# A change to a kernel

A Trainium2 kernel in raw Bass. Each change is traced through the code before it is run; then its result is given, and at the end why.

## The inputs

From the reference program:

~~~python
D_MODEL = 1024
BATCH = 1
SEQ = 512
DEPTH = 1
DEC_BATCH = 1
DEC_SEQ = 1024
PAST_LEN = 128
HEAD_DIM = 64
N_HEADS = D_MODEL // HEAD_DIM
A_HEADS = N_HEADS // 2
A_KV_HEADS = 2
A_GROUP = A_HEADS // A_KV_HEADS
A_RADIUS = 128
B_HEADS = N_HEADS - A_HEADS
B_DILATIONS = ((128, 1), (512, 4), (2048, 16))
A_WIDTH = A_HEADS * HEAD_DIM
A_KV_WIDTH = A_KV_HEADS * HEAD_DIM
B_WIDTH = B_HEADS * HEAD_DIM
MIX_WIDTH = A_WIDTH + B_WIDTH
IN_WIDTH = A_WIDTH + 2 * A_KV_WIDTH + 3 * B_WIDTH
N_EXPERTS = 16
N_GROUPS = 4
EXPERTS_PER_GROUP = N_EXPERTS // N_GROUPS
TOP_K = 2
D_EXPERT = 256
D_SHARED = 256
DEEPNORM_ALPHA = (2 * DEPTH) ** 0.25
DEEPNORM_BETA = (8 * DEPTH) ** -0.25
LN_EPS = 1e-5
RMS_EPS = 1e-6
kernel_name = "hybrid_bidir_window_dilated_moe_encoder"
_drawn_inputs = setup_inputs
def setup_inputs(seed: int = 0) -> dict:
    key = jax.random.key(seed)
    ks = jax.random.split(key, 22)
    nrm = jax.random.normal
    f32 = jnp.float32
    col_scale = jnp.concatenate([
        jnp.ones((A_WIDTH + A_KV_WIDTH,), f32),
        jnp.full((A_KV_WIDTH,), DEEPNORM_BETA, f32),
        jnp.ones((2 * B_WIDTH,), f32),
        jnp.full((B_WIDTH,), DEEPNORM_BETA, f32)])
    return {
        "x_prompt": nrm(ks[0], (BATCH, SEQ, D_MODEL), f32),
        "x_sample": nrm(ks[1], (DEC_BATCH, DEC_SEQ, D_MODEL), f32),
        "w_in": nrm(ks[2], (DEPTH, D_MODEL, IN_WIDTH), f32) * D_MODEL ** -0.5 * col_scale,
        "sink_a": nrm(ks[3], (DEPTH, A_HEADS), f32),
        "norm_a": 1.0 + 0.02 * nrm(ks[4], (DEPTH, A_WIDTH), f32),
        "norm_b": 1.0 + 0.02 * nrm(ks[5], (DEPTH, B_WIDTH), f32),
        "w_out": nrm(ks[6], (DEPTH, MIX_WIDTH, D_MODEL), f32) * MIX_WIDTH ** -0.5 * DEEPNORM_BETA,
        "ln1_g": 1.0 + 0.02 * nrm(ks[7], (DEPTH, D_MODEL), f32),
        "ln1_b": 0.02 * nrm(ks[8], (DEPTH, D_MODEL), f32),
        "w_router": nrm(ks[9], (D_MODEL, N_EXPERTS), f32) * D_MODEL ** -0.5,
        "router_bias": 0.01 * nrm(ks[10], (N_EXPERTS,), f32),
        "w_gate": nrm(ks[11], (DEPTH, N_EXPERTS, D_MODEL, D_EXPERT), f32) * D_MODEL ** -0.5,
        "w_up": nrm(ks[12], (DEPTH, N_EXPERTS, D_MODEL, D_EXPERT), f32) * D_MODEL ** -0.5,
        "w_down": nrm(ks[13], (DEPTH, N_EXPERTS, D_EXPERT, D_MODEL), f32) * D_EXPERT ** -0.5 * DEEPNORM_BETA,
        "ws_gate": nrm(ks[14], (DEPTH, D_MODEL, D_SHARED), f32) * D_MODEL ** -0.5,
        "ws_up": nrm(ks[15], (DEPTH, D_MODEL, D_SHARED), f32) * D_MODEL ** -0.5,
        "ws_down": nrm(ks[16], (DEPTH, D_SHARED, D_MODEL), f32) * D_SHARED ** -0.5 * DEEPNORM_BETA,
        "ln2_g": 1.0 + 0.02 * nrm(ks[17], (DEPTH, D_MODEL), f32),
        "ln2_b": 0.02 * nrm(ks[18], (DEPTH, D_MODEL), f32),
    }
def setup_inputs(seed=0):
    import zlib
    import numpy as np
    out = dict(_drawn_inputs(seed))
    spreads = {}
    factors = {}
    for name, (base, spread) in spreads.items():
        noise = np.random.default_rng([zlib.crc32(name.encode()), seed]).standard_normal(out[name].shape)
        drawn = base * np.exp(spread * noise) if base else spread * noise
        out[name] = __import__('jax').numpy.asarray(drawn.astype(out[name].dtype))
    for name, factor in factors.items():
        out[name] = (out[name] * factor).astype(out[name].dtype)
    return out
~~~

## The kernel

This version passes the check below. Parts that the changes do not touch are left out, as marked.

~~~python
import numpy as np
import concourse.bass as bass
from concourse import mybir
from contextlib import ExitStack
FP32 = mybir.dt.float32
FP32R = mybir.dt.float32r
I32 = mybir.dt.int32
U32 = mybir.dt.uint32
ALU = mybir.AluOpType
ACT = mybir.ActivationFunctionType
AX = mybir.AxisListType
P = 128
D = 1024
KD = D // P
SEQS = ((0, 512), (512, 1024))
TOKENS = 1536
TILES = TOKENS // P
HD = 64
PAIRS = 4
OW = HD + 2
NE = 16
NGRP = 4
DE = 256
ALPHA = 2.0 ** 0.25
LN_EPS = 1e-5
# ... lines 26 to 28 left out
ST = 256
EARLY = 3
LATE = TOKENS // ST - EARLY
SLOT_TILES = (2 * TOKENS + NE * (ST - 1)) // ST // 2 * 2 + 2
MIN_PAIRS = 2 * TOKENS // ST // 2
COLS = SLOT_TILES * 2
# ... lines 35 to 37 left out
GT = 512
# ... lines 39 to 43 left out
OT_UNIT = 55
# ... lines 45 to 52 stand in the diff
    slopes = np.exp2(-8.0 * h / 16).astype(np.float32)
    p = np.arange(P)[:, None]
    hd8 = np.float32(8.0)
    def table(step, ok, slope, mult=None):
        t = -slope * np.abs(step).astype(np.float32)
# ... lines 58 to 68 left out
    tab_2 = np.stack([np.stack([table(4 * rel_2, mult2 > 0, slopes[1::2][2 * i + half], mult2)
                                for half in range(2)], 1) for i in range(PAIRS)])
    row = np.zeros((P, 512), np.float32)
    row[:, 0:128] = np.eye(P)
# ... lines 73 to 80 stand in the diff
                  tab_a, tab_1, tab_2, const, out):
# ... lines 82 to 88 stand in the diff
            return ctx.enter_context(nc.sbuf_tensor(name, list(shape), I32))
        def cut(tensor):
            at = [0]
            def take(*dims):
                n = int(np.prod(dims))
                v = tensor[:, at[0]:at[0] + n]
                at[0] += n
                assert at[0] <= tensor.shape[1], (tensor.name, at[0])
                if len(dims) == 2:
                    v = v.rearrange("p (a b) -> p a b", b=dims[1])
                if len(dims) == 3:
                    v = v.rearrange("p (a b c) -> p a b c", b=dims[1], c=dims[2])
                return v
# ... lines 102 to 112 stand in the diff
        rbias = take(NE)
        nsink = take(8)
# ... lines 115 to 120 stand in the diff
        gcol = take(2)
# ... lines 122 to 131 stand in the diff
        def whole(t, w):
# ... lines 133 to 135 left out
        RAW = 2 * D + KD * D
        with ExitStack() as phase:
# ... lines 138 to 171 left out
            zeros = take(256)
        with ExitStack() as phase:
# ... lines 174 to 179 left out
            with ExitStack() as part:
                part.enter_context(nc.sbuf_tensor("oT0_space", [P, OT0], FP32))
# ... lines 182 to 207 left out
        with ExitStack() as phase:
            phase.enter_context(nc.sbuf_tensor("xg2_space", [P, RAW + 8 * D], FP32))
            xg2 = split_pair(phase, "xgT2", KD * 2 * P)
        d_work = ctx.enter_context(nc.sbuf_tensor("d_work", [P, RAW + TILES * D], FP32))
        take, _ = cut(d_work)
        slab = take(2, D)
# ... lines 214 to 217 left out
        base = take(TILES, D)
        with ExitStack() as phase:
# ... lines 220 to 231 left out
            den = take(TILES)
# ... lines 233 to 236 left out
            cmpj = take(SLOT_TILES, NE)
            ej = take(SLOT_TILES)
# ... lines 239 to 244 stand in the diff
        h_hi, h_lo = split_pair(ctx, "hT", 2 * 512)
# ... lines 246 to 253 stand in the diff
        move(2048)
# ... lines 255 to 259 left out
        zsum, minus_mean, mean_32, zvar, rstd2 = (tri[:, TILES * c:TILES * c + TILES] for c in range(5))
        bank = [ctx.enter_context(nc.psum_tensor(f"bank{b}", [P, 512], FP32)) for b in range(8)]
        names = """id_loaded c_loaded x_ld0 x_ld1 xt_made xts_ready
            v_made v_ready vb_st0 vb_st1 proj_made proj_hi proj_ready dup_done dup_q ta_loaded t1_loaded t2_loaded
            v1_loaded v2_loaded qk_made biased exp_done pT_made pT_ready pv_made o_ready  steps_begun steps_late zeros_ready y_zeroed
            o_st0 o_st1 o_st2 wo_loaded wr_loaded ln1_loaded
            wv_ld0 wv_ld1 wv_ld2 wv_ld3 wv_ld4 wv_ld5 wv_ld6 wv_ld7 wv_hi wv_made xs_hi wraw_ld wq_hi wq_lo wo_hi wo_lo
# ... lines 267 to 277 stand in the diff
        for g in range(3):
            s0, L = SEQS[g > 0]
            for half in range(2):
                hp = slice(HD * half, HD * half + HD)
# ... lines 282 to 289 left out
        for g in range(3):
            s0, L = SEQS[g > 0]
            nb = L // P
            for half in range(2):
                hp = slice(HD * half, HD * half + HD)
                for t in range(4):
# ... lines 296 to 299 left out
                    rows = [(64 if m in (0, nb) else P) for m in (j, j + 1)]
# ... lines 301 to 314 left out
        BLOCKS = [(0, g) for g in range(3)] + [(k, g) for g in range(3) for k in (1, 2)]
# ... lines 316 to 324 left out
        PLAN = proj_plan([(0, 5), (6, 11), (12, 17), (18, 24), (25, 31), (33, 41), (42, 51), (52, 61), (62, 71)])
        PLAN_LAST = proj_plan([(0, 5), (6, 10), (11, 16), (17, 24), (25, 33), (35, 46)])
# ... lines 327 to 329 left out
        def splits(last):
            end = group_end(PLAN_LAST if last else PLAN)
# ... lines 332 to 336 left out
        LATE0 = EARLY + 6
# ... lines 338 to 345 left out
        def _(sp):
# ... lines 347 to 353 left out
            def wait(sem, value):
                sp.wait_ge(S[sem], value)
                if not isinstance(value, int):
                    sp.sem_inc(S["steps_begun"], 1)
# ... lines 358 to 399 left out
            def dup(n, what, g, slot, keys):
                wait("proj_ready", n + 1)
                cols = slice(GT * g, GT * g + GT)
                for half in range(2):
                    rows = slice(HD * half, HD * half + HD)
# ... lines 405 to 448 left out
            def store_o(b, i):
                kind, g = BLOCKS[b]
                wait("o_ready", i * 18 + 2 * b + 2)
                rows = o_d[GT * g:GT * g + GT, bass.ds(i * (2 * OW) + 2 * PAIRS * kind * OW, 2 * OW)]
                rows = rows.rearrange("(s r) e -> s r e", r=4) if kind == 2 else rows.rearrange("(t p) e -> p t e", p=P)
                sp.dma_start(rows, ost[b % 3].rearrange("p t h e -> p t (h e)")).then_inc(o_st[b % 3], 16)
# ... lines 455 to 467 stand in the diff
                else:
                    wait("qk_made", i * UNITS + 1)
                    dup(GROUPS * i + (PRE - 1), "q", 1, 1, None)
                load_v1(i)
                load_v2(i)
# ... lines 473 to 484 stand in the diff
                    sp.wait_ge(S["proj_made"], PRE + GROUPS * i + 3)
# ... lines 486 to 488 left out
                    sp.dma_start(raw_o[:, 4:8, :], w_out[512:1024].rearrange("(k p) n -> p k n", p=P))\
# ... lines 490 to 503 stand in the diff
                    store_o(3, i)
                    dup_pair(4, i)
                    store_o(4, i)
# ... lines 507 to 520 stand in the diff
                store_o(5, i)
# ... lines 522 to 530 left out
                if not last:
                    wait("qk_made", i * UNITS + 56)
                    dup_pair(7, i)
                store_o(7, i)
                if not last:
                    wait("biased", i * UNITS + 72)
# ... lines 537 to 545 left out
            wait("o_ready", 18 * PAIRS)
            sp.wait_ge(S["pT_ready"], UNITS * PAIRS)
            sp.dma_start(xr[:, 0, :], x_t[0]).then_inc(xr_ld[0], 16)
            def load_raw_gu(gate_w, up_w):
                sp.dma_start(raw_gu[:, :, 0:DE], gate_w.rearrange("(k p) f -> p k f", p=P)).then_inc(S["wg_ld"], 16)
                sp.dma_start(raw_gu[:, :, DE:2 * DE], up_w.rearrange("(k p) f -> p k f", p=P))\
                  .then_inc(S["wg_ld"], 16)
            def load_raw_d(w):
                sp.dma_start(raw_d, w.rearrange("(k p) n -> p k n", p=P)).then_inc(S["wd_ld"], 16)
# ... lines 555 to 577 left out
            x1_two = x1_d.rearrange("(q h p) d -> q p h d", h=2, p=P)
            for q in range(EARLY):
                for h in range(2):
                    sp.wait_ge(S[f"x1_st{h}"], 16 * (q + 1))
                if q == 1:
                    sp.wait_ge(S["op_made"], TILES)
# ... lines 584 to 592 stand in the diff
            load_raw_gu(w_gate[first], w_up[first])
            sp.wait_ge(S["table_ready"], 1)
            more = sp.value_load(more_i[0:1, 0:1], min_val=MIN_PAIRS - 2, max_val=SLOT_TILES // 2 - 2)
            def load_d(j):
                e = sp.value_load(ej_i[0:1, bass.ds(j, 1)], min_val=0, max_val=NE - 1)
                sp.wait_ge(S["wd_lo"], j * 4 + 4)
                load_raw_d(w_down[e])
            def load_gu(j):
                e = sp.value_load(ej_i[0:1, bass.ds(j, 1)], min_val=0, max_val=NE - 1)
                sp.wait_ge(S["wg_lo"], j * KD + KD)
                load_raw_gu(w_gate[e], w_up[e])
            with sp.Fori(0, more * 2 + 3) as j:
                load_gu(j + 1)
                load_d(j)
            wait("wg_lo", (more * 2 + 5) * KD)
# ... lines 608 to 615 stand in the diff
            load_late(0)
            load_d(more * 2 + 3)
            load_late(1)
            wait("wd_lo", more * 8 + 20)
            load_raw_d(ws_down)
            for n in range(2, LATE):
                load_late(n)
# ... lines 623 to 628 stand in the diff
                sp.dma_start(out_t[t], ob[:, t % 2, :]).then_inc(out_st[t % 2], 16)
# ... lines 630 to 632 left out
        def _(pe):
# ... lines 634 to 691 left out
            def qk(u, i, last):
                kind, half, q_hi, q_lo, k, n, tab, v = kinds[u]
# ... lines 694 to 702 left out
            def pT(u, i, last):
                kind, half, q_hi, q_lo, k, n, tab, v = kinds[u]
# ... lines 705 to 919 left out
            for t in range(TILES):
                rest = TILES - t
# ... lines 922 to 924 left out
            last.then_inc(S["cum_made"], 1)
            dgu(2, 0, 2)
            ddn(1, 1, 0, 1)
            pe.wait_ge(S["id_need"], 1)
# ... lines 929 to 932 left out
            last.then_inc(S["idm_made"], 1)
# ... lines 934 to 940 left out
            more = pe.value_load(more_i[0:1, 0:1], min_val=MIN_PAIRS - 2, max_val=SLOT_TILES // 2 - 2)
# ... lines 942 to 947 left out
            end = more * 2 + (EARLY + 4 + LATE - 1)
# ... lines 949 to 951 left out
        def _(act):
            def copy(o, i):
                return nc.scalar.activation(o, i, ACT.Copy)
            def two_banks(dst, banks, sem):
# ... lines 956 to 963 stand in the diff
                dst = xT[:, t // 4, 0, :, P * (t % 4):P * (t % 4) + P]
# ... lines 965 to 1028 left out
            def pair(i, last):
                end = group_end(PLAN_LAST if last else PLAN)
# ... lines 1031 to 1060 left out
            def squares(t, s, junk=bank[7][:]):
                act.wait_ge(S["merged"], t + 1)
                for h in range(2):
                    last = nc.scalar.activation(junk, om_of(t, s)[:, 512 * h:512 * h + 512], ACT.Square,
                                                scale=512 ** -0.5, accum_out=ssq[:, s, h:h + 1])
# ... lines 1066 to 1094 left out
            def xg_high(q, half, n, banks=bank[2:4]):
                act.wait_ge(S["xgT_made"], 2 * q + half + 1)
# ... lines 1097 to 1112 left out
            def gu_high(n_k, k, w):
                nc.scalar.activation(w[0][:, bass.ds(k * 512, 512)], raw_gu.rearrange("p k f -> p (k f)")
                                     [:, bass.ds(k * 512, 512)], ACT.Copy).then_inc(S["wg_hi"], 1)
# ... lines 1116 to 1120 left out
            act.wait_ge(S["o_ready"], 18 * PAIRS)
# ... lines 1122 to 1128 stand in the diff
            with act.Fori(0, TILES // 2 - 3) as i:
                for s in range(2):
                    c_step(2 * i + 4 + s, s, lambda d: True)
# ... lines 1132 to 1138 stand in the diff
                    act.wait_ge(S["idm_made"], 1)
                    act.wait_ge(S["table_ready"], 1)
                act.wait_ge(S["gx_made"], q - 1)
                for k in range(KD):
                    gu_high(0, k, w_gu[gu_slot(s, n)])
            def dn_split(q, n):
                if n == 0:
                    act.wait_ge(S["wd_ld"], 16)
                    act.wait_ge(S["res_done"], TILES)
                else:
                    act.wait_ge(S["wd_ld"], (q - (EARLY - 2)) * 16)
                    act.wait_ge(S["dx_made"], 2 * q)
                flat = raw_d.rearrange("p k n -> p (k n)")
                for c in range(4):
                    copy(wd_hi[:, 512 * c:512 * c + 512], flat[:, 512 * c:512 * c + 512]).then_inc(S["wd_hi"], 1)
            def y_rows(q, half):
# ... lines 1155 to 1180 stand in the diff
                    gu_split(q + 1, 1 - s, n + 1)
# ... lines 1182 to 1184 left out
                    x1t(TILES - 1, banks=bank[5:7])
# ... lines 1186 to 1200 stand in the diff
                    xg_high(q + 1, 0, n + 1)
                if n == LATE0:
# ... lines 1203 to 1205 left out
                if n == 0:
                    lg(TILES - 1)
# ... lines 1208 to 1217 stand in the diff
                if not last and not soon and n != EARLY - 1:
# ... lines 1219 to 1225 left out
                elif not last and not soon:
                    xg_high(q + 1, 1, n + 1)
                if EARLY <= n - 1 < LATE0 - 1:
# ... lines 1229 to 1235 stand in the diff
                nc.scalar.activation(minus_mean[:, c], zsum[:, c], ACT.Copy, scale=-1.0 / D)
                nc.scalar.activation(mean_32[:, c], zsum[:, c], ACT.Copy, scale=-1.0 / D / 32)
                act.drain()
                nc.scalar.activation(zjunk, base[:, t, :], ACT.Square, scale=1.0 / 32,
                                     bias=mean_32[:, c], accum_out=zvar[:, c]).then_inc(S["z_var"], 1)
# ... lines 1241 to 1248 left out
            more = act.value_load(more_i[0:1, 0:1], min_val=MIN_PAIRS - 2, max_val=SLOT_TILES // 2 - 2)
            with act.Fori(0, more) as i:
                d_step(2 * i + (EARLY + 3), 0, EARLY + 3)
                d_step(2 * i + (EARLY + 4), 1, EARLY + 4)
# ... lines 1253 to 1265 stand in the diff
            def xt(t):
# ... lines 1267 to 1296 left out
            def bias(u, i, last):
                kind, half, q_hi, q_lo, k, n, tab, v = kinds[u]
# ... lines 1299 to 1304 left out
                V.tensor_tensor_reduce(out=prob[:, u % 2, 0:n], in0=bank[u % 2][:, 0:n], in1=tab,
                                       scale=-(HD ** -0.5), scalar=BIG, op0=ALU.add, op1=ALU.min,
# ... lines 1307 to 1323 left out
            def pair(i, last):
                end = group_end(PLAN_LAST if last else PLAN)
# ... lines 1326 to 1458 left out
            def gu_split(q, s, n):
                flat = raw_gu.rearrange("p k f -> p (k f)")
                w_hi, w_lo = w_gu[gu_slot(s, n)]
                for k in range(KD):
                    w = slice(512 * k, 512 * k + 512)
                    dve.wait_ge(S["wg_hi"], (q - (EARLY - 1)) * KD + (k + 1))
                    V.tensor_tensor(w_lo[:, w], flat[:, w], plain(w_hi[:, w]), ALU.subtract)\
                     .then_inc(S["wg_lo"], 1)
            def dn_split(q, n):
                flat = raw_d.rearrange("p k n -> p (k n)")
                for c in range(4):
                    w = slice(512 * c, 512 * c + 512)
                    dve.wait_ge(S["wd_hi"], c + 1 if n == 0 else (q - (EARLY - 1)) * 4 + (c + 1))
                    V.tensor_tensor(wd_lo[:, w], flat[:, w], plain(wd_hi[:, w]), ALU.subtract)\
# ... lines 1473 to 1484 stand in the diff
                V.tensor_tensor(hx[:, s, :], sg[:, s, :], bank[1][:], ALU.mult).then_inc(S["hx_made"], 1)
            def h_low(q, s):
# ... lines 1487 to 1497 stand in the diff
                if n > LATE0 + 1:
                    add_shared(q - 2, EARLY + n - 2 - LATE0, 1)
                if EARLY <= n - 1 <= LATE0:
# ... lines 1501 to 1514 stand in the diff
                gated(q, s)
                if not last and not soon:
                    xg_low(q + 1, 0, n + 1)
# ... lines 1518 to 1523 stand in the diff
                n = val.shape[1] * val.shape[2] // 4
                v4, c4, r4_ = (a.rearrange("p t e -> p (t e)").rearrange("p (n f) -> p n f", f=4)
                               for a in (val, tmp, rk))
                V.tensor_copy(r4_, start.unsqueeze(1).to_broadcast([P, n, 4]))
# ... lines 1528 to 1548 left out
            def route_groups():
# ... lines 1550 to 1556 left out
                V.scalar_tensor_tensor(flat(msk[:, 0:TILES, :]).rearrange("p (n f) -> p n f", f=4),
                                       flat(grank).unsqueeze(2).to_broadcast([P, TILES * NGRP, 4]), 0.5,
                                       flat(rank).rearrange("p (n f) -> p n f", f=4),
                                       ALU.is_lt, ALU.mult).then_inc(S["cum_need"], 1)
                dve.drain()
                V.tensor_tensor(flat(msc), flat(msk[:, 0:TILES, :]), flat(score), ALU.mult)
                dve.drain()
# ... lines 1564 to 1569 stand in the diff
                V.tensor_copy(slot, bank[2][:, 0:TILES * NE].rearrange("p (t e) -> p t e", e=NE))\
                 .then_inc(S["cum_read"], 1)
                dve.drain()
                V.tensor_scalar(ntil_i[:], ntil_i[:], ST.bit_length() - 1, None, ALU.arith_shift_right)
# ... lines 1574 to 1587 left out
                V.tensor_scalar(ej_i[:], ej, float(NE - 1), None, ALU.min).then_inc(S["ej_ready"], 1)
# ... lines 1589 to 1610 left out
            def route_tables():
# ... lines 1612 to 1619 left out
                for h in range(2):
                    last = V.tensor_tensor(oneB[:, h::2, 0, :], oneB[:, h::2, 0, :],
                                           token_id.unsqueeze(2).to_broadcast([P, TILES, COLS]), ALU.mult)
# ... lines 1623 to 1630 stand in the diff
                    dve.wait_ge(S["ln2_loaded"], 32)
                dve.wait_ge(S["z_rstd"], t + 1)
                if t > 1:
                    dve.wait_ge(out_st[s], t // 2 * 16)
                dve.drain()
                V.scalar_tensor_tensor(zb, base[:, t, :], minus_mean[:, t:t + 1], ln2g, ALU.add, ALU.mult)
                dve.drain()
                V.scalar_tensor_tensor(ob[:, s, :], zb, rstd2[:, t:t + 1], ln2b, ALU.mult, ALU.add)\
                 .then_inc(S["fin_ready"], 1)
# ... lines 1640 to 1670 left out
            more = dve.value_load(more_i[0:1, 0:1], min_val=MIN_PAIRS - 2, max_val=SLOT_TILES // 2 - 2)
# ... lines 1672 to 1674 left out
            d_step(more * 2 + (EARLY + 3), 0, EARLY + 5)
            for n in range(LATE):
# ... lines 1677 to 1690 stand in the diff
            G = nc.gpsimd
            def rsqrt(dst, src, eps):
                G.tensor_tensor(dst, src, eps.to_broadcast([P, dst.shape[1]]), ALU.add)
                pool.drain()
                return G.tensor_tensor(dst, dst, minus_half.to_broadcast([P, dst.shape[1]]), ALU.pow)
            def c_step(t, s, ok, k=None):
# ... lines 1697 to 1699 left out
                if ok(-1):
                    pool.wait_ge(S["ln_var"], t)
                    rsqrt(rstd[:, 1 - s, :], mv[:, 1 - s, 1:2], eps_ln).then_inc(S["ln_rstd"], 1)
                if k is not None:
                    pool.wait_ge(S["wg_hi"], k + 1)
                    w = bass.ds(k * 512, 512)
                    G.tensor_tensor(gu1[1][:, w], raw_gu.rearrange("p k f -> p (k f)")[:, w],
                                    plain(gu1[0][:, w]), ALU.subtract).then_inc(S["wg_lo"], 1)
# ... lines 1708 to 1713 left out
                c_step(t, t % 2, lambda d, t=t: 0 <= t + d < TILES)
# ... lines 1715 to 1724 stand in the diff
                for h in range(2):
                    G.indirect_dma_start(out=xg[:, h, :], out_offset=None, in_=x1_d,
                                         in_offset=bass.IndirectOffsetOnAxis(ap=idc[:, h:h + 1].bitcast(U32),
                                                                             axis=0)).then_inc(S["g_ld"], 16)
# ... lines 1729 to 1780 stand in the diff
def kernel(**inputs):
# ... lines 1782 to 1800 left out
~~~

## The check

Each version is built for the chip and then run in the instruction-level simulator with its race detector on. The run must end, and the outputs must be finite and agree with the reference within bounds. A version can fail by a data race, a semaphore race, a deadlock, NaN or inf, wrong values, a read of memory that it has not written, or a refusal by the build. The simulator fills memory that was never written with NaN and refuses most reads of bytes that still belong to an earlier tile.

## Change 1, to the kernel above

~~~diff
--- before.py
+++ after.py
@@ -45,8 +45,6 @@
 OP_UNIT = 58
 OP_UNITS = 12
 OT0 = 10752
-ZERO_PARTS = 16
-ROWS = 4
 BIG = 3.0e38
 def constants():
     h = np.arange(1, 17, dtype=np.float32)
@@ -73,8 +71,9 @@
     row[:, 128:256] = np.arange(P)[:, None] < np.arange(P)[None, :]
     row[:, 256:384] = np.arange(P)[None, :]
     row[:, 384:384 + COLS] = np.arange(COLS)[None, :]
-    row[:, 440:440 + TILES] = np.arange(TILES)[None, :] * P + np.arange(P)[:, None]
+    row[:, 440:440 + TILES] = np.arange(TILES)[None, :] * P + np.arange(P)[:, None] - TOKENS
     row[:, 452:456] = 3 - np.arange(4)[None, :]
+    row[:, 456] = np.arange(P)
     return {"tab_a": tab_a, "tab_1": tab_1, "tab_2": tab_2, "const": row}
 def encoder_layer(nc, x, w_in, sink, norm_a, norm_b, w_out, ln1_g, ln1_b, w_router, router_bias,
                   w_gate, w_up, w_down, ws_gate, ws_up, ws_down, ln2_g, ln2_b,
@@ -82,7 +81,7 @@
     vb_d = nc.dram_tensor("vb_scratch", (TOKENS, 512), FP32, kind="Internal").ap()
     o_d = nc.dram_tensor("o_scratch", (TOKENS, 3 * PAIRS * 2 * OW), FP32, kind="Internal").ap()
     x1_d = nc.dram_tensor("x1_scratch", (TOKENS, D), FP32, kind="Internal").ap()
-    y_d = nc.dram_tensor("y_scratch", (SLOT_TILES * ST, D), FP32, kind="Internal").ap()
+    acc_d = nc.dram_tensor("acc_scratch", (TOKENS + P, D), FP32, kind="Internal").ap()
     ctx = ExitStack()
     with ctx:
         def isb(name, *shape):
@@ -102,11 +101,11 @@
             def move(word):
                 at[0] = word
             return take, move
-        keep = ctx.enter_context(nc.sbuf_tensor("keep", [P, 1088], FP32))
+        keep = ctx.enter_context(nc.sbuf_tensor("keep", [P, 1089], FP32))
         take, _ = cut(keep)
         cst = take(512)
         ident, tri, iota_p = cst[:, 0:128], cst[:, 128:256], cst[:, 256:384]
-        token_id, rank0 = cst[:, 440:440 + TILES], cst[:, 452:456]
+        token_id, rank0, row_p = cst[:, 440:440 + TILES], cst[:, 452:456], cst[:, 456:457]
         iota_j = cst[:, 384:384 + COLS]
         logits = take(TILES, NE)
         w_rt = take(KD, NE)
@@ -115,6 +114,7 @@
         gains = take(KD)
         minus_half = take(1)
         eps_ln = take(1)
+        eps_z = take(1)
         eps_rms = take(1)
         ones = take(P)
         gtab = take(COLS)
@@ -122,10 +122,12 @@
         two_i = isb("two_i", P, TILES, 2)
         rq_i = isb("rq_i", P, 2, TILES * 2)
         idtab = isb("idtab", P, COLS)
+        dsttab = isb("dsttab", P, COLS)
         ntil_i = isb("ntil_i", P, NE)
         ej_i = isb("ej_i", P, SLOT_TILES)
         more_i = isb("more_i", P, 2)
         idc = isb("idc", P, 2)
+        dstc = isb("dstc", P, 2)
         def split_pair(stack, name, words):
             return [stack.enter_context(nc.sbuf_tensor(name + part, [P, words], FP32R))
                     for part in ("_hi", "_lo")]
@@ -239,6 +241,7 @@
             rq = take(2, TILES * 2)
             oneB = take(2 * TILES, 2, COLS)
             oneA = take(2 * TILES, P)
+            spare = take(COLS)
         gu0 = split_pair(ctx, "w_gu0", GU)
         xg1 = split_pair(ctx, "xgT", KD * 2 * P)
         wd_hi, wd_lo = split_pair(ctx, "w_dn", 2 * D)
@@ -246,8 +249,6 @@
         xg = ctx.enter_context(nc.sbuf_tensor("xg", [P, 2, D], FP32))
         with ExitStack() as phase:
             xg3 = split_pair(phase, "xgT3", KD * 2 * P)
-            rbuf_t = phase.enter_context(nc.sbuf_tensor("rbuf", [P, ROWS * D], FP32))
-            rbuf = rbuf_t[:].rearrange("p (b d) -> p b d", d=D)
         gu1 = split_pair(ctx, "w_gu1", GU)
         w_gu = (gu0, gu1)
         take, move = cut(d_work)
@@ -267,11 +268,11 @@
             od_ld0 od_ld1 xr_ld0 xr_ld1 x1_st0 x1_st1 op_made res_done oT_made oT_hi oT_lo om_ready
             merge_need merge_exp merged squares rms_rstd ln_var ln_rstd x1_ready x1T_made x1T_ready
             lg_made lg_ready lgexp_done
-            rows_ld rows1_ld base_set wg_ld wd_ld wg_hi wg_lo wd_hi wd_lo xgT_made xg_hi xg_lo gx_made sg_ready
+            rows_ld rows1_ld base_ld acc_st acc_copied wg_ld wd_ld wg_hi wg_lo wd_hi wd_lo xgT_made xg_hi xg_lo gx_made sg_ready
             hx_made h_hi h_lo dx_made y_read0 y_read1 y_st0 y_st1
-            cum_need cum_made cum_read ej_ready id_need idm_made table_ready ids_col gathers_begun g_ld late_ld
-            gcol_ready ln2_loaded z_added z_var z_eps z_rstd fin_ready out_st0 out_st1""".split()
-        names += [f"e_add{t}" for t in range(TILES)] + [f"r_ld{b}" for b in range(ROWS)]
+            cum_need cum_made cum_read ej_ready id_need idm_made table_ready ids_col dst_col gathers_begun stores_begun g_ld late_ld
+            gcol_ready ln2_loaded z_var z_eps z_rstd fin_ready out_st0 out_st1""".split()
+        names += [f"acc_ld{t}" for t in range(TILES)]
         S = {n: ctx.enter_context(nc.semaphore(n)) for n in names}
         block = ctx.enter_context(nc.Block())
         kinds = []
@@ -455,13 +456,9 @@
             def dup_pair(n, i):
                 what, g, slot = PROJ[n]
                 dup(PRE + GROUPS * i + n, what, g, slot, KB)
-            def zero_y(n):
-                rest = (SLOT_TILES * ST - 2 * TOKENS) // ZERO_PARTS
-                sp.dma_start(y_d[bass.ds(n * rest + 2 * TOKENS, rest), :]
-                             .rearrange("(p a) (h d) -> p (a h) d", p=P, d=256),
-                             zeros.unsqueeze(1).to_broadcast([P, 4 * rest // P, 256]))\
-                  .then_inc(S["y_zeroed"], 16)
             sp.wait_ge(S["zeros_ready"], 1)
+            sp.dma_start(acc_d[TOKENS:TOKENS + P, :].rearrange("p (h d) -> p h d", d=256),
+                         zeros.unsqueeze(1).to_broadcast([P, 4, 256])).then_inc(S["y_zeroed"], 16)
             def pair(i, last):
                 if i == 0:
                     dup(PRE - 1, "k", 0, None, KB)
@@ -473,12 +470,10 @@
                 wait("qk_made", i * UNITS + 8)
                 dup_pair(0, i)
                 store_o(0, i)
-                zero_y(i * 4 + 0)
                 if not last:
                     load_kb(i + 1, 3 * i + 4)
                 dup_pair(1, i)
                 store_o(1, i)
-                zero_y(i * 4 + 1)
                 wait("qk_made", i * UNITS + 16)
                 dup_pair(2, i)
                 if last:
@@ -490,14 +485,10 @@
                       .then_inc(S["wo_loaded"], 16)
                 store_o(2, i)
                 if not last:
-                    zero_y(i * 4 + 2)
-                if not last:
                     wait("biased", i * UNITS + 24)
                     sp.dma_start(tA, tab_a[i + 1]).then_inc(S["ta_loaded"], 16)
                 dup_pair(3, i)
-                if last:
-                    zero_y(i * 4 + 2)
-                else:
+                if not last:
                     load_qa(i + 1, 3 * i + 5)
                 wait("qk_made", i * UNITS + 24)
                 if last:
@@ -507,14 +498,12 @@
                     sp.wait_ge(o_st[0], 16 * 11 + 16)
                     sp.wait_ge(o_st[1], 16 * 11 + 16)
                     sp.dma_start(odt[0], od_t[0]).then_inc(od_ld[0], 16)
-                    zero_y(i * 4 + 3)
                     dup_pair(5, i)
                     sp.dma_start(ln1g, ln1_g.partition_broadcast(P)).then_inc(S["ln1_loaded"], 16)
                     sp.dma_start(ln1b, ln1_b.partition_broadcast(P)).then_inc(S["ln1_loaded"], 16)
                 else:
                     dup_pair(4, i)
                     store_o(3, i)
-                    zero_y(i * 4 + 3)
                     wait("qk_made", i * UNITS + 40)
                     dup_pair(5, i)
                     store_o(4, i)
@@ -584,9 +573,15 @@
                     sp.dma_start(xg[:], x1_two[q]).then_inc(S["rows1_ld"], 16)
                     continue
                 if q > 1:
-                    sp.wait_ge(S["base_set"], 2)
                     sp.wait_ge(S["xgT_made"], 2)
                 sp.dma_start(slab, x1_two[q]).then_inc(S["rows_ld"], 16)
+            for q in range(EARLY):
+                sp.dma_start(base[:, 2 * q:2 * q + 2, :], x1_two[q]).then_inc(S["base_ld"], 16)
+            for h in range(2):
+                sp.wait_ge(S[f"x1_st{h}"], 16 * (TILES // 2))
+            late = slice(EARLY * ST, TOKENS)
+            sp.dma_start(acc_d[late].rearrange("(p a) d -> p (a d)", p=P),
+                         x1_d[late].rearrange("(p a) d -> p (a d)", p=P)).then_inc(S["acc_copied"], 16)
             sp.wait_ge(S["ej_ready"], 1)
             sp.wait_ge(S["wg_lo"], KD)
             first = sp.value_load(ej_i[0:1, 0:1], min_val=0, max_val=NE - 1)
@@ -608,8 +603,6 @@
             load_raw_gu(ws_gate, ws_up)
             def load_late(n):
                 wait("xgT_made", (more * 2 + (EARLY + 4 + n)) * 2)
-                if n > 0:
-                    sp.wait_ge(S["base_set"], 2 * (EARLY + n))
                 for h in range(2):
                     sp.dma_start(xg[:, h, :], x1_d[ST * (EARLY + n) + P * h:ST * (EARLY + n) + P * h + P, :])\
                       .then_inc(S["late_ld"], 16)
@@ -623,6 +616,11 @@
             wait("wg_lo", (more * 2 + 6) * KD)
             sp.dma_start(ln2g, ln2_g.partition_broadcast(P)).then_inc(S["ln2_loaded"], 16)
             sp.dma_start(ln2b, ln2_b.partition_broadcast(P)).then_inc(S["ln2_loaded"], 16)
+            for half in range(2):
+                wait("y_st0" if half == 0 else "y_st1", more * 32 + 64)
+            acc_t = acc_d.rearrange("(t p) d -> t p d", p=P)
+            for t in (0, 1, 6, 7, 2, 3, 8, 9, 4, 5, 10, 11):
+                sp.dma_start(base[:, t, :], acc_t[t]).then_inc(S[f"acc_ld{t}"], 16)
             out_st = (S["out_st0"], S["out_st1"])
             for t in range(TILES):
                 sp.wait_ge(S["fin_ready"], t + 1)
@@ -956,8 +954,7 @@
                 copy(dst[:, 0:4, :], banks[0][:].rearrange("p (k c) -> p k c", c=P))
                 copy(dst[:, 4:8, :], banks[1][:].rearrange("p (k c) -> p k c", c=P)).then_inc(sem, 1)
             vb_st = (S["vb_st0"], S["vb_st1"])
-            for n, c in (("vb_st0", 16), ("vb_st1", 16), ("o_st0", 16), ("o_st1", 16), ("o_st2", 16),
-                         ("y_st0", 16), ("y_st1", 16)):
+            for n, c in (("vb_st0", 16), ("vb_st1", 16), ("o_st0", 16), ("o_st1", 16), ("o_st2", 16)):
                 act.sem_inc(S[n], c)
             def xt(t):
                 act.wait_ge(S["xt_made"], t + 1)
@@ -1122,7 +1119,7 @@
             for t in range(2):
                 c_step(t, t % 2, lambda d, t=t: 0 <= t + d < TILES, t)
             act.wait_ge(S["wg_ld"], 32)
-            act.wait_ge(S["y_zeroed"], 16 * ZERO_PARTS)
+            act.wait_ge(S["y_zeroed"], 16)
             for t in range(2, 4):
                 c_step(t, t % 2, lambda d, t=t: 0 <= t + d < TILES)
                 gu_high(0, t - 2, gu1)
@@ -1132,7 +1129,6 @@
                     gu_high(0, 2 * i + 2 + s, gu1)
             for t in range(TILES - 2, TILES):
                 c_step(t, t % 2, lambda d, t=t: 0 <= t + d < TILES, t)
-            y_t = y_d.rearrange("(t p) d -> t p d", p=P)
             def gu_split(q, s, n):
                 act.wait_ge(S["wg_ld"], (q - (EARLY - 2)) * 32)
                 if n == EARLY:
@@ -1155,26 +1151,23 @@
                 act.wait_ge(S["dx_made"], 2 * q + half + 1)
                 if half == 0:
                     act.wait_ge(S["gcol_ready"], q - (EARLY - 1))
-                act.wait_ge(S["y_st0" if half == 0 else "y_st1"], (q - (EARLY - 1)) * 16)
+                if not (isinstance(q, int) and q == EARLY):
+                    act.wait_ge(S["y_st0" if half == 0 else "y_st1"], (q - EARLY) * 16)
                 for c in range(2):
                     last = nc.scalar.activation(slab[:, half, 512 * c:512 * c + 512], bank[4 + 2 * half + c][:],
                                                 ACT.Copy, scale=gcol[:, half:half + 1])
                 last.then_inc(S["y_read0" if half == 0 else "y_read1"], 1)
-                act.wait_ge(S["y_read0" if half == 0 else "y_read1"], q + 1)
-                act.dma_start(y_t[2 * q + (half - 2 * EARLY)], slab[:, half, :])\
-                   .then_inc(S["y_st0" if half == 0 else "y_st1"], 16)
-            def base_set(tile, rows):
-                for h in range(2):
-                    nc.scalar.activation(base[:, 2 * tile + h, :], rows[:, h, :], ACT.Copy, scale=ALPHA)\
-                      .then_inc(S["base_set"], 1)
+            acc_two = acc_d[0:TOKENS].rearrange("(q h p) d -> q p h d", h=2, p=P)
+            def store_early():
+                for tile in range(EARLY):
+                    for half in range(2):
+                        act.wait_ge(S["y_read0" if half == 0 else "y_read1"], tile + 1)
+                    act.dma_start(acc_two[tile], base[:, 2 * tile:2 * tile + 2, :]).then_inc(S["acc_st"], 16)
             def d_step(q, s, n):
                 last = n == LATE0 + LATE - 1
                 soon = n in (0, EARLY, LATE0)
                 if EARLY <= n - 2 < LATE0 - 1:
                     y_rows(q - 2, 1)
-                if n == LATE0:
-                    act.wait_ge(S["late_ld"], 32)
-                    base_set(EARLY, xg)
                 if EARLY <= n - 1 <= LATE0:
                     dn_split(q - 1, n - 1)
                 if EARLY < n + 1 <= LATE0:
@@ -1186,15 +1179,6 @@
                 if n == 1:
                     for h in range(2):
                         act.wait_ge(S[f"x1_st{h}"], 16 * (TILES // 2))
-                if n == 1:
-                    act.wait_ge(S["rows1_ld"], 16)
-                    base_set(n, xg)
-                elif n < EARLY:
-                    act.wait_ge(S["rows_ld"], 16 * (n // 2 + 1))
-                    base_set(n, slab)
-                if n > LATE0:
-                    act.wait_ge(S["late_ld"], 32 * (n - LATE0 + 1))
-                    base_set(EARLY + n - LATE0, xg)
                 if n == LATE0:
                     y_rows(q - 1, 0)
                 if soon:
@@ -1208,10 +1192,15 @@
                     act.wait_ge(S["lg_ready"], TILES)
                     nc.scalar.activation(score.rearrange("p t e -> p (t e)"), logits.rearrange("p t e -> p (t e)"),
                                          ACT.Exp, scale=-1.0).then_inc(S["lgexp_done"], 1)
-                if last:
-                    act.wait_ge(S["wg_lo"], (q - (EARLY - 2)) * KD - (LATE - 1) * KD)
+                if n == EARLY:
+                    store_early()
+                if n == LATE0 + 1:
+                    act.wait_ge(S["wg_lo"], (q - (EARLY - 2)) * KD - KD)
                     act.sem_inc(S["steps_late"], 1)
                     for t in range(2):
+                        z_stats(t)
+                if last:
+                    for t in range(2, 5):
                         z_stats(t)
                 act.wait_ge(S["gx_made"], q + 1)
                 nc.scalar.activation(sg[:, s, :], bank[0][:], ACT.Silu).then_inc(S["sg_ready"], 1)
@@ -1229,7 +1218,9 @@
                     y_rows(q - 1, 0)
             def z_stats(t):
                 c = slice(t, t + 1)
-                act.wait_ge(S["z_added"], t + 1)
+                act.wait_ge(S[f"acc_ld{t}"], 16)
+                if t >= 2 * EARLY:
+                    act.wait_ge(S["y_read0" if t % 2 == 0 else "y_read1"], more * 2 + (EARLY + 5 + t // 2 - EARLY))
                 act.drain()
                 nc.scalar.activation(zjunk, base[:, t, :], ACT.Copy, accum_out=zsum[:, c])
                 act.drain()
@@ -1253,13 +1244,14 @@
             d_step(more * 2 + (EARLY + 3), 0, EARLY + 5)
             for n in range(LATE):
                 d_step(more * 2 + (EARLY + 4 + n), (n + 1) % 2, LATE0 + n)
-            for t in range(2, TILES):
+            for t in range(5, TILES):
                 z_stats(t)
         @block.vector
         def _(dve):
             V = nc.vector
             V.memset(ones, 1.0)
             V.memset(eps_ln, LN_EPS)
+            V.memset(eps_z, LN_EPS / ALPHA ** 2)
             V.memset(eps_rms, RMS_EPS)
             V.memset(minus_half, -0.5)
             V.memset(zeros, 0.0).then_inc(S["zeros_ready"], 1)
@@ -1473,12 +1465,13 @@
                      .then_inc(S["wd_lo"], 1)
             def add_shared(q, tile, half):
                 dve.wait_ge(S["dx_made"], 2 * q + half + 1)
-                dve.wait_ge(S["base_set"], 2 * tile + half + 1)
                 if tile >= EARLY:
-                    dve.wait_ge(S[f"e_add{2 * tile + half}"], 16)
+                    dve.wait_ge(S[f"acc_ld{2 * tile + half}"], 16)
+                else:
+                    dve.wait_ge(S["base_ld"], 16 * EARLY)
                 for c in range(2):
                     b = base[:, 2 * tile + half, 512 * c:512 * c + 512]
-                    last = V.tensor_tensor(b, b, bank[4 + 2 * half + c][:], ALU.add)
+                    last = V.scalar_tensor_tensor(b, bank[4 + 2 * half + c][:], 1.0 / ALPHA, b, ALU.mult, ALU.add)
                 last.then_inc(S["y_read0" if half == 0 else "y_read1"], 1)
             def gated(q, s):
                 dve.wait_ge(S["sg_ready"], q + 1)
@@ -1487,11 +1480,6 @@
                 dve.wait_ge(S["h_hi"], q + 1)
                 V.tensor_tensor(h_lo[:, s * 512:s * 512 + 512], hx[:, s, :],
                                 plain(h_hi[:, s * 512:s * 512 + 512]), ALU.subtract).then_inc(S["h_lo"], 1)
-            def add_rows(t):
-                dve.wait_ge(S[f"r_ld{t % ROWS}"], 16 * (t // ROWS) + 16)
-                dve.wait_ge(S[f"e_add{t}"], 16)
-                dve.drain()
-                V.tensor_tensor(base[:, t, :], base[:, t, :], rbuf[:, t % ROWS, :], ALU.add).then_inc(S["z_added"], 1)
             def d_step(q, s, n):
                 last = n == LATE0 + LATE - 1
                 soon = n in (0, EARLY, LATE0)
@@ -1501,14 +1489,9 @@
                     dn_split(q - 1, n - 1)
                 if EARLY < n + 1 <= LATE0:
                     gu_split(q + 1, 1 - s, n + 1)
-                if n == LATE0 + 1:
-                    add_rows(0)
-                    add_rows(1)
                 if last:
-                    add_rows(2)
-                    z_out(0, 0)
-                    add_rows(3)
-                    z_out(1, 1)
+                    for t in range(1, 5):
+                        z_out(t, t % 2)
                 if soon:
                     xg_low(q + 1, 0, n + 1)
                     xg_low(q + 1, 1, n + 1)
@@ -1518,6 +1501,8 @@
                 h_low(q, s)
                 if not last and not soon:
                     xg_low(q + 1, 1, n + 1)
+                if n == LATE0 + 1:
+                    z_out(0, 0)
                 if n > LATE0:
                     add_shared(q - 1, EARLY + n - 1 - LATE0, 0)
             def ranks(val, tmp, rk, start):
@@ -1564,6 +1549,8 @@
                 V.tensor_reduce(den, msc, AX.X, ALU.add)
                 dve.drain()
                 V.reciprocal(den, den)
+                dve.drain()
+                V.tensor_scalar(den, den, 1.0 / ALPHA, None, ALU.mult)
             def route_slots():
                 dve.wait_ge(S["cum_made"], 1)
                 V.tensor_scalar(ntil_i[:], bank[2][:, TILES * NE:(TILES + 1) * NE], float(ST - 1), None, ALU.add)
@@ -1623,8 +1610,13 @@
                 last.then_inc(S["id_need"], 1)
             def route_done():
                 dve.wait_ge(S["idm_made"], 1)
+                ids = bank[2][:, 0:COLS]
                 V.tensor_copy(gtab, bank[2][:, COLS:2 * COLS])
-                V.tensor_copy(idtab[:], bank[2][:, 0:COLS]).then_inc(S["table_ready"], 1)
+                V.tensor_scalar(spare, ids, 0.0, row_p, ALU.is_equal, ALU.mult)
+                V.tensor_scalar(idtab[:], ids, float(TOKENS), float(TOKENS - 1), ALU.add, ALU.min)
+                dve.drain()
+                V.scalar_tensor_tensor(dsttab[:], ids, float(TOKENS), spare, ALU.add, ALU.add)\
+                 .then_inc(S["table_ready"], 1)
             out_st = (S["out_st0"], S["out_st1"])
             def z_out(t, s):
                 if t == 0:
@@ -1677,14 +1669,11 @@
                 d_step(more * 2 + (EARLY + 4 + n), (n + 1) % 2, LATE0 + n)
             end = more * 2 + (EARLY + 4 + LATE - 1)
             add_shared(end - 1, EARLY + LATE - 2, 1)
-            for t in range(2, 4):
-                add_rows(t + 2)
+            for t in range(5, 7):
                 z_out(t, t % 2)
             for half in range(2):
                 add_shared(end, EARLY + LATE - 1, half)
-            for t in range(4, TILES):
-                if t + 2 < TILES:
-                    add_rows(t + 2)
+            for t in range(7, TILES):
                 z_out(t, t % 2)
         @block.gpsimd
         def _(pool):
@@ -1715,10 +1704,8 @@
             pool.wait_ge(S["table_ready"], 1)
             for h in range(2):
                 pool.wait_ge(S[f"x1_st{h}"], 16 * (TILES // 2))
-            def gather(q, s):
+            def gather(q):
                 pool.wait_ge(S["xgT_made"], q * 2)
-                if s == 0:
-                    pool.wait_ge(S["base_set"], 4)
                 G.tensor_copy(idc[:], idtab[:, bass.ds((q - EARLY) * 2, 2)]).then_inc(S["ids_col"], 1)
                 pool.wait_ge(S["ids_col"], q - (EARLY - 1))
                 pool.sem_inc(S["gathers_begun"], 1)
@@ -1729,52 +1716,47 @@
             def weights(q):
                 pool.wait_ge(S["y_read1"], q)
                 G.tensor_copy(gcol, gtab[:, bass.ds((q - EARLY) * 2, 2)]).then_inc(S["gcol_ready"], 1)
-            gather(EARLY, 0)
-            gather(EARLY + 1, None)
+            def add_to_tokens(q):
+                G.tensor_copy(dstc[:], dsttab[:, bass.ds((q - EARLY) * 2, 2)]).then_inc(S["dst_col"], 1)
+                pool.wait_ge(S["dst_col"], q - (EARLY - 1))
+                if not isinstance(q, int):
+                    pool.wait_ge(S["y_st0"], (q - EARLY) * 16)
+                    pool.wait_ge(S["y_st1"], (q - EARLY) * 16)
+                else:
+                    pool.wait_ge(S["y_zeroed"], 16)
+                    pool.wait_ge(S["acc_copied"], 16)
+                    pool.wait_ge(S["acc_st"], 16 * EARLY)
+                for half in range(2):
+                    pool.wait_ge(S["y_read0" if half == 0 else "y_read1"], q + 1)
+                    pool.sem_inc(S["stores_begun"], 1)
+                    G.indirect_dma_start(out=acc_d,
+                                         out_offset=bass.IndirectOffsetOnAxis(ap=dstc[:, half:half + 1].bitcast(U32),
+                                                                              axis=0),
+                                         in_=slab[:, half, :], in_offset=None, compute_op=ALU.add)\
+                     .then_inc(S["y_st0" if half == 0 else "y_st1"], 16)
+            gather(EARLY)
+            gather(EARLY + 1)
+            weights(EARLY)
+            gather(EARLY + 2)
+            gather(EARLY + 3)
+            add_to_tokens(EARLY)
+            weights(EARLY + 1)
             more = pool.value_load(more_i[0:1, 0:1], min_val=MIN_PAIRS - 2, max_val=SLOT_TILES // 2 - 2)
-            with pool.Fori(0, more * 2 + 2) as i:
-                weights(i + EARLY)
-                gather(i + (EARLY + 2), None)
+            with pool.Fori(0, more * 2) as i:
+                gather(i + (EARLY + 4))
+                add_to_tokens(i + (EARLY + 1))
+                weights(i + (EARLY + 2))
             end = more * 2 + (EARLY + 3)
+            add_to_tokens(end - 2)
             weights(end - 1)
+            add_to_tokens(end - 1)
             weights(end)
-            for half in range(2):
-                pool.wait_ge(S["y_st0" if half == 0 else "y_st1"], more * 32 + 80)
-                pool.sem_inc(S["gathers_begun"], 1)
-            def first_rows(t):
-                if t >= 2 * EARLY:
-                    pool.wait_ge(S["base_set"], t + 1)
-                G.indirect_dma_start(out=base[:, t, :], out_offset=None, in_=y_d,
-                                     in_offset=bass.IndirectOffsetOnAxis(ap=two_i[:, t, 0:1].bitcast(U32), axis=0),
-                                     compute_op=ALU.add).then_inc(S[f"e_add{t}"], 16)
-            def second_rows(t):
-                if t >= ROWS:
-                    pool.wait_ge(S["z_added"], t - ROWS + 1)
-                G.indirect_dma_start(out=rbuf[:, t % ROWS, :], out_offset=None, in_=y_d,
-                                     in_offset=bass.IndirectOffsetOnAxis(ap=two_i[:, t, 1:2].bitcast(U32), axis=0))\
-                 .then_inc(S[f"r_ld{t % ROWS}"], 16)
-            def z_rsqrt(t, s):
+            add_to_tokens(end)
+            for t in range(TILES):
                 pool.wait_ge(S["z_var"], t + 1)
-                G.tensor_tensor(rstd2[:, t:t + 1], zvar[:, t:t + 1], eps_ln, ALU.add).then_inc(S["z_eps"], 1)
+                G.tensor_tensor(rstd2[:, t:t + 1], zvar[:, t:t + 1], eps_z, ALU.add).then_inc(S["z_eps"], 1)
                 pool.wait_ge(S["z_eps"], t + 1)
                 G.tensor_tensor(rstd2[:, t:t + 1], rstd2[:, t:t + 1], minus_half, ALU.pow).then_inc(S["z_rstd"], 1)
-            for t in (6, 7):
-                first_rows(t)
-            for t in range(3):
-                first_rows(t)
-                second_rows(t)
-            for t in (8, 9):
-                first_rows(t)
-            for t in range(3, 2 * EARLY):
-                first_rows(t)
-                second_rows(t)
-                z_rsqrt(t - 3, t % 2)
-            for t in (10, 11):
-                first_rows(t)
-            for t in range(2 * EARLY, TILES + 3):
-                if t < TILES:
-                    second_rows(t)
-                z_rsqrt(t - 3, t % 2)
 _WEIGHTS = ["w_in", "sink_a", "norm_a", "norm_b", "w_out", "ln1_g", "ln1_b", "w_router", "router_bias",
             "w_gate", "w_up", "w_down", "ws_gate", "ws_up", "ws_down", "ln2_g", "ln2_b"]
 _WHOLE = {"w_router", "router_bias"}
~~~

### Trace

1. Diff inventory.
 - Constants: `ZERO_PARTS` and `ROWS` go. Column 440.. becomes token − 1536, and column 456 becomes the partition number.
 - DRAM: `y_d` becomes `acc_d`, 1536 + 128 rows.
 - SBUF: `keep` grows by one word (`eps_z`). `dsttab`, `dstc` and `spare` are new; `rbuf` goes.
 - Semaphores: `base_set`, `z_added`, `e_add*`, `r_ld*` go. `base_ld`, `acc_st`, `acc_copied`, `dst_col`, `stores_begun`, `acc_ld*` come.
 - SP: one zero store, `base` tiles 0..5 loaded by DMA, late x1 rows copied into `acc_d`, and at the end `acc_d` loaded into `base`.
 - ACT: `base_set` goes, `store_early` comes, `y_rows` no longer stores, and `z_stats` moves earlier.
 - DVE: shared output scaled by 1/ALPHA, `add_rows` gone, `den` scaled, two tables made in `route_done`.
 - Pool: `add_to_tokens` scatters with accumulate, in a rebuilt loop.

2. Shapes. `SLOT_TILES` = (3072 + 4080)//256 = 27, //2*2 + 2 = 28, so `COLS` = 56. Columns 384..439, 440..451, 452..455 and 456 are disjoint and below 512. `keep` adds `take(1)` for `eps_z` and one word. Removing `rbuf` frees a phase alias only. The owner of the `spare` phase and its size are left out. The first `gu0` use at `n == EARLY` waits `table_ready`, which follows the last `spare` read.

3. Table values. An empty slot has matmul result 0; a real one has token − 1536, never 0. `idtab` = min(id + 1536, 1535) is in range. `dsttab` is the token, or 1536 + p when empty. `spare` is written, drained, then read. The operands are one PSUM tensor, immediates and a [P,1] scalar, which DVE takes. Inside one DMA the 128 destinations are distinct, as the Trainium skill's DMA page requires.

4. Arithmetic. LN(ALPHA·x + y) with eps equals LN(x + y/ALPHA) with eps/ALPHA². Shared output takes 1/ALPHA, routed gates take it through `den`, and `eps_z` matches. The reciprocal is drained before the in-place scale. This closes.

5. Counts. Scatters cover q = 3, then 4..more*2+3, then end−2, end−1, end with end = more*2+6. That is more*2+4 scatters, so each `y_st` ends at more*32+64, which is SP's wait. Gathers are 3..6, then 7..more*2+6. Weights are 3, 4, then 5..more*2+4, then the last two. No q is missing. Without the initial 16, `y_rows(3)` waits nothing and `y_rows(4)` waits 16, so `slab` is protected from its scatter.

6. Does the pool order stall? `gather(6)` waits `xgT_made` 12, then `add_to_tokens(3)` waits y_read 4, then `weights(4)` lets `y_rows(4, 0)` go. The printed ACT code puts `y_rows(3, 1)` at the start of a later step, and of the `weights` calls it needs only `weights(3)`. No cycle appears. `store_early` needs `y_read1` ≥ 3 before Silu of step 3. DVE's early `add_shared` calls are in left-out lines, so their place is not decided here.

7. `acc_d` initialisation. The first scatter waits `y_zeroed` 16, `acc_copied` 16 and `acc_st` 48. All rows are written first, and later scatters wait both previous `y_st` counts. SP's final reads wait both totals. This closes between tiles.

8. What orders half 0 and half 1 of one tile? The loop waits `y_read0`, issues the accumulate for half 0, waits `y_read1`, and issues half 1. Nothing waits the new `y_st0` count in between. Real tokens of one expert differ across halves, but empty slots use 1536 + p in both. An expert tail of, say, 40 rows leaves half 0 partitions 40..127 and half 1 partitions 0..127 empty, so rows 1576..1663 are named by both DMAs. The DMA page says an accumulate reads then writes its destination with nothing holding the bytes, and that nothing orders DMAs without a semaphore wait. The added values are zero and rows 1536+ are never loaded, so results survive. The access is still an unordered read-modify-write of the same DRAM bytes. Wholly empty last tiles would make both halves name the same rows too.

9. Is `dstc` free when rewritten? `G.tensor_copy(dstc[:], ...)` is the first line of `add_to_tokens(q)`; the waits on `y_st0` and `y_st1` come after it. From `add_to_tokens(end-2)` to `add_to_tokens(end-1)` stands only `weights(end-1)`, whose `y_read1` ≥ end−1 was already met. The copy can therefore run while scatter end−2 still takes its offsets. The GPSIMD page says consecutive Pool instructions are no barrier between the Q7 cores, and cores 0 and 1 build descriptors while others may copy. This is a second unordered pair, in SBUF.

10. `base` tiles 8..11. `xg2_space` is RAW + 8·D words, so `xgT2` appears to alias `base[:, 8:12]` if `base` starts at RAW. Formerly `base_set` wrote tiles 8, 9 at step LATE0+1, after Silu of LATE0 had waited `gx_made`. Now SP loads them after `y_st` and `xgT_made` alone. Which slot feeds step LATE0 is left out, so this stays possible.

11. `z_stats` on ACT at LATE0+1 waits `wg_lo` at (more*2+6)*KD, the count SP uses before loading `ln2g`. `zjunk`'s place is left out. `z_out` runs on DVE after its own `dn_split`.

12. Weighing. Counts, values and initialisation close. The two halves accumulating into shared spare rows come first, since this needs only padding that reaches into half 0 and no printed wait separates them. The early overwrite of `dstc` is next, and the `base` reload third. The numbers would probably agree, so the forecast is a race report rather than wrong values. The doubt is how finely indirect accesses are tracked.

Verdict before the run: it fails with a data race (chance of passing: 30 in 100).

### Result

The version failed with a data race.

~~~text
RaceCondition: Single-core race (core 0)
WRITE(dstc) without proper synchronization with prior op READ(dstc) that updates y_st0 to 16, but this WRITE only waited on y_st0 >= 0.
Prior Instruction I-12105 :  PL DMACopy out=[dt.float32@acc_scratch_set:[[1024, 1664], [1, 1024]]] in=[dt.float32@d_work_set:[[22528, 128], [1, 1024]], dt.uint32@dstc_set:[[2, 128], [1, 1]], R[Pool_last_index_12103]] queue=qPoolDynamic mode=Copy oob_is_err=True cce_op=AluOpType.add single_packet=False ant_dge_precooked=False  update:S[y_st0]+=16
Current Instruction I-12151 :  PL TensorCopy out=[dt.int32@dstc_set:[[2, 128], [1, 2]]] in=[dt.int32@dsttab_set:R[Pool_tmp_12158][[56, 128], [1, 2]]]  update:S[dst_col]++1
~~~

## Trying a fix

Step 9 found it: the `dstc` copy, I-12151, precedes the `y_st0` wait, so scatter I-12105, which raises `y_st0` to 16, may still read its offsets. Both waits must precede the copy. Step 8's unordered half 0 and half 1 accumulates are mended too.

~~~diff
--- before.py
+++ after.py
@@ -1718,6 +1718,4 @@
                 G.tensor_copy(gcol, gtab[:, bass.ds((q - EARLY) * 2, 2)]).then_inc(S["gcol_ready"], 1)
             def add_to_tokens(q):
-                G.tensor_copy(dstc[:], dsttab[:, bass.ds((q - EARLY) * 2, 2)]).then_inc(S["dst_col"], 1)
-                pool.wait_ge(S["dst_col"], q - (EARLY - 1))
                 if not isinstance(q, int):
                     pool.wait_ge(S["y_st0"], (q - EARLY) * 16)
@@ -1727,6 +1725,10 @@
                     pool.wait_ge(S["acc_copied"], 16)
                     pool.wait_ge(S["acc_st"], 16 * EARLY)
+                G.tensor_copy(dstc[:], dsttab[:, bass.ds((q - EARLY) * 2, 2)]).then_inc(S["dst_col"], 1)
+                pool.wait_ge(S["dst_col"], q - (EARLY - 1))
                 for half in range(2):
                     pool.wait_ge(S["y_read0" if half == 0 else "y_read1"], q + 1)
+                    if half == 1:
+                        pool.wait_ge(S["y_st0"], (q - (EARLY - 1)) * 16)
                     pool.sem_inc(S["stores_begun"], 1)
                     G.indirect_dma_start(out=acc_d,
~~~

Each copy into `dstc` now follows the full counts of both earlier scatters, and half 1 follows half 0. The waits count only DMAs that Pool issued before, and neither those DMAs nor their inputs need anything later from Pool, so no deadlock should follow. The doubts are a fault that the early stop hid, chiefly the reload of `base` tiles 8 to 11 from step 10, and whether the left-out places of `zjunk` and `spare` are free. Chance of passing: 75 in 100.

The patched version passed the check.

The pass bears out step 9's cause; the patched version was not run on a chip. Moving the copy cures the fault. The half 1 wait adds more order than the results need and gives up the halves' overlap; no run tested it alone. A second `dstc` buffer could serve too, so "must" is too strong. "The waits count only DMAs that Pool issued before" is false: `y_zeroed`, `acc_copied` and `acc_st` count DMAs of SP and ACT.

## Why change 1 failed

The deciding rule, from the message, is that, with no drain between, a DMA's offset read counts as open until a wait that follows its completion. Before the change `dstc` did not exist: ACT stored the rows by plain DMA, and the final gathers took offsets from `two_i`. `gather` shows the sound order: its `xgT_made` wait precedes the refill of `idc`. The step from `g_ld` to `xgT_made` lies in left-out lines.

On a chip, the reported pair has `gather(7)` and its `ids_col` wait between, which may shelter it if offsets are read while descriptors are built. From end−2 to end−1 only the unwaited `gcol` copy intervenes. The GPSIMD page says consecutive Pool instructions are no barrier between cores, so other cores can overwrite offsets while cores 0 and 1 build descriptors. Harm is likely there; not run.

The trace in hindsight. Step 9 holds the real cause, though shown at the tail rather than at q = 3 to 4, and step 12 ranks it second.

Step 12 is false in "The two halves accumulating into shared spare rows come first": the reported pair is on `dstc`. Step 8's overlap would be a hazard by the DMA page where a tail leaves part of half 0 empty, but no run reported it, and the patched version orders it. It adds zeros to rows never loaded, so results survive either way.

Step 10 is false in "after `y_st` and `xgT_made` alone": SP also waits `wg_lo` at (more*2+6)*KD. Its alias doubt rested on left-out lines; the patched version keeps it, unreported.

Recounted and right: 28 slot tiles, 56 columns, more*2+4 scatters, more*32+64.

To carry over. When an indirect DMA takes its offsets from a small reused buffer and no drain stands between, check that a wait which follows the previous DMA's completion, directly or through another engine's semaphore, stands before the copy that refills the buffer, not merely before the next DMA.
